# A change to a kernel

A Trainium2 kernel in raw Bass. Each change is traced through the code before it is run; then its result is given, and at the end why.

## The inputs

From the reference program:

~~~python
D_MODEL = 2048
BATCH = 1
SEQ = 256
DEPTH = 2
FFN_HIDDEN = ((8 * D_MODEL + 3 * 256 - 1) // (3 * 256)) * 256
SC_WIDTH = D_MODEL // 2
SC_KERNEL = 3
DN_HEADS = 8
DN_HEAD_DIM = 128
DN_WIDTH = DN_HEADS * DN_HEAD_DIM
DN_CONV = 4
DN_CHUNK = 64
HY_WIDTHS = [SC_WIDTH, SC_WIDTH, SC_WIDTH, 3 * DN_WIDTH, DN_WIDTH, DN_HEADS, DN_HEADS]
HY_COLS = sum(HY_WIDTHS)
NSA_HEADS = 16
NSA_KV_HEADS = 4
NSA_HEAD_DIM = 128
NSA_KV_WIDTH = NSA_KV_HEADS * NSA_HEAD_DIM
CMP_BLOCK = 32
CMP_STRIDE = 16
CMP_HIDDEN = 2 * NSA_HEAD_DIM
SEL_BLOCK = 64
N_SELECT = 16
WINDOW = 512
SEL_Q_BLOCK = 16
WIN_Q_BLOCK = 128
NSA_WIDTHS = [NSA_HEADS * NSA_HEAD_DIM] + [NSA_KV_WIDTH] * 6 + [3 * NSA_HEADS]
NSA_COLS = sum(NSA_WIDTHS)
ATTN_SCALE = NSA_HEAD_DIM ** -0.5
ROPE_THETA = 10000.0
LN_EPS = 1e-5
NORM_EPS = 1e-6
NEG_INF = -1e30
DEEPNORM_ALPHA = (2 * DEPTH) ** 0.25
DEEPNORM_BETA = (8 * DEPTH) ** -0.25
N_EVEN = (DEPTH + 1) // 2
N_ODD = DEPTH // 2
~~~

The reference program's inputs, by name, type and shape:

~~~text
x: float32 [1, 256, 2048]
positions: int32 [1, 256]
ln_mix_g: float32 [2, 2048]
ln_mix_b: float32 [2, 2048]
ln_ffn_g: float32 [2, 2048]
ln_ffn_b: float32 [2, 2048]
ffn_w_in: float32 [2, 2048, 11264]
ffn_w_out: float32 [2, 5632, 2048]
hy_w_in: float32 [1, 2048, 7184]
sc_conv_w: float32 [1, 3, 1024]
dn_conv_w: float32 [1, 4, 3072]
dn_a_log: float32 [1, 8]
dn_dt_bias: float32 [1, 8]
dn_norm_w: float32 [1, 128]
hy_w_out: float32 [1, 2048, 2048]
nsa_w_in: float32 [1, 2048, 5168]
cmp_pos_k: float32 [1, 32, 128]
cmp_w1_k: float32 [1, 4096, 256]
cmp_w2_k: float32 [1, 256, 128]
cmp_pos_v: float32 [1, 32, 128]
cmp_w1_v: float32 [1, 4096, 256]
cmp_w2_v: float32 [1, 256, 128]
nsa_w_out: float32 [1, 2048, 2048]
~~~

## The kernel

This version passes the check below. Parts that the changes do not touch are left out, as marked.

~~~python
from contextlib import ExitStack
import numpy as np
import concourse.bass as bass
from concourse import mybir
F32 = mybir.dt.float32
F32R = mybir.dt.float32r
I32 = mybir.dt.int32
ALU = mybir.AluOpType
ACT = mybir.ActivationFunctionType
AX = mybir.AxisListType
ds = bass.ds
P = 128
D = 2048
KT = D // P
SEQ = 256
NT = SEQ // P
# ... lines 17 to 25 left out
DH = 128
# ... lines 27 to 33 left out
SCALE = DH ** -0.5
# ... lines 35 to 44 left out
class Plan:
    def __init__(self):
        self.slab, self.chunk = {}, {}
# ... lines 48 to 53 left out
        ):
            self.slab[name], self.chunk[name] = s, c
            s, c = s + slabs, c + chunks
def trunk(nc, x_in, positions, ln_mix_g, ln_mix_b, ln_ffn_g, ln_ffn_b, ffn_w_in, ffn_w_out,
# ... lines 58 to 61 left out
    S, C = plan.slab, plan.chunk
    ctx = ExitStack()
    with ctx:
# ... lines 65 to 87 left out
        ones = sb("ones", [P, P])
        upper = sb("upper", [P, P])
# ... lines 90 to 97 left out
        eps_nm = sb("eps_nm", [P, 1])
        half_pi = sb("half_pi", [P, 1])
        sm = sb("sm", [P, 16, 16])
        misc_w = sb("misc_w", [P, 136])
# ... lines 102 to 108 left out
        qkvT = part(24 * SEQ, "p (f t) -> p f t", f=24)
# ... lines 110 to 112 left out
        v_tok = part(2048, "p (t h d) -> p t h d", t=NT, h=DNH)
        z_tok = part(2048, "p (t h d) -> p t h d", t=NT, h=DNH)
        vT = qkvT[:, 16:24, :]
        vT_flat = big[:, 16 * SEQ:24 * SEQ]
        gb_flat = gb[:, :, :].rearrange("p a n -> p (a n)")
        def dn_tile(n):
            base, m = (gb_flat, n) if n < 8 else (vT_flat, n - 8)
            return base[:, m * 512:(m + 1) * 512].rearrange("p (h d) -> p h d", h=4)
# ... lines 121 to 126 stand in the diff
        hid = yt_flat[:, 1024:2048].rearrange("p (t n) -> p t n", t=NT)
        used = 0
        qT = part(NH * SEQ, "p (h t) -> p h t", h=NH)
        ksT = part(2 * NG * SEQ, "p (b h t) -> p b h t", b=2, h=NG)
        gates_out = ksT[:, 0, 0, :]
        vs = part(2 * NT * 512, "p (b t n) -> p b t n", b=2, t=NT)
        kcT = part(2 * NG * SEQ, "p (b h t) -> p b h t", b=2, h=NG)
        kcmpT = part(64)
# ... lines 135 to 158 left out
        gates = sm[:, 8:14, :].rearrange("p a b -> p (a b)").rearrange("p (t n) -> p t n", t=NT)
# ... lines 160 to 172 left out
        sp_free = [sem(f"sp_free{n}") for n in range(4)]
        x_in_sem, small_in, nsa_in = sem("x_in_sem"), sem("small_in"), sem("nsa_in")
        gb_in, out_done = sem("gb_in"), sem("out_done")
        consts, pool_chain, x_scaled = sem("consts"), sem("pool_chain"), sem("x_scaled")
        dve, act_done = sem("dve"), sem("act_done")
        var_ready, std_ready, nmr_ready, x_normed = sem("var_ready"), sem("std_ready"), sem("nmr_ready"), sem("x_normed")
        xt_hi_ready, xt_lo_ready = sem("xt_hi_ready"), sem("xt_lo_ready")
        stage_free, silu_done = sem("stage_free"), sem("silu_done")
# ... lines 181 to 183 left out
        for_act, for_pe, from_act, gb_free = sem("for_act"), sem("for_pe"), sem("from_act"), sem("gb_free")
        block = ctx.enter_context(nc.Block())
        def pair(c):
            return bank[2 * (c % 2)], bank[2 * (c % 2) + 1]
        K, n_uses = {}, 0
        def uses(names):
            nonlocal n_uses
            for name in names:
                K[name] = n_uses
# ... lines 193 to 200 stand in the diff
                uses([("row", t, hh), ("beta", t, hh), ("kk", t, hh), ("kq", t, hh)])
            uses([("eT", t, hh) for hh in range(2)])
            for n in range(1, len(BLOCKS)):
                uses([("g", t, n, hh) for hh in range(2)])
                for hh in range(2):
                    uses([("x", t, n, hh)] + [("t", t, n, hh)] * (n < len(BLOCKS) - 1))
            if t:
                for hh in range(2):
                    uses([("ks", hh), ("qs", hh)])
            uses([("v", t, hh) for hh in range(2)])
            for hh in range(2):
                uses([("o", t, hh)] + [("s", hh)] * (t == 0))
            uses([("y", t, hh) for hh in range(2)])
        uses([("xT", 1, u) for u in range(8)])
        uses([("ffn", 0, n) for n in range(2 * FFN // CH)])
        uses([("xT", 2, u) for u in range(8)])
        uses([("gates",), ("kh",), ("kcmp",), ("kcmpT",), ("vh",), ("vcmp",)])
        uses([("kv", b, a) for b in range(2) for a in range(2)])
        for g in range(NG):
            uses([("q", 2 * g + a) for a in range(2)])
            for t in range(NT):
                uses([("c", g, t)] + [("s", g, t, b, k) for b in range(2) for k in range(t + 1)])
                uses([("cT", g, t)] + [("pT", g, t, b, k) for b in range(2) for k in range(t + 1)])
                uses([("co", g, t)] + [("po", g, t, b) for b in range(2)] + [("oT", g, t)])
        uses([("xT", 3, u) for u in range(8)])
        uses([("ffn", 1, n) for n in range(2 * FFN // CH)])
        def sp_bank(name):
            return bank[4 + K[name] % 4]
        def wait_sp(eng, name, i=None, per=0):
            eng.wait_ge(sp_ready[K[name] % 4], at(K[name] // 4 + 1, i, per // 4))
        def wait_sp_read(eng, name):
            eng.wait_ge(sp_free[K[name] % 4], K[name] // 4 + 1)
        chunk_end = {}
        for name, m in (("ba", 0), ("z0", 1), ("z1", 1), ("qkv", 6), ("sc", 6), ("ffn0", 22), ("gates", 0), ("kc", 1), ("vc", 1), ("w1", 2),
                        ("kv", 4), ("q", 4), ("ffn1", 22)):
            for n in range(m or 1):
                chunk_end[C[name] + n] = 2 * S[name] + (8 * (n + 1) if m else 2)
        FP, n_fp = {}, 0
        def hands(names):
            nonlocal n_fp
# ... lines 241 to 247 stand in the diff
            for n in range(1, len(BLOCKS)):
                hands([("m", t, n, hh) for hh in range(2)])
            hands([("rhs", t, hh) for hh in range(2)])
            hands([("on", t, hh) for hh in range(2)])
        @block.sync
        def _(sp):
            def slab(s, src, view, i=None, per=0):
# ... lines 255 to 261 left out
            def small(name, w):
                lo = w.shape[-1] - P
                slab(S[name], w[:, lo:lo + P].rearrange("(k p) n -> p k n", p=P),
                     lambda v: v.rearrange("p (k n) -> p k n", k=KT))
            def chunk(s, w, col, i=None, per=0):
                for quad in range(4):
                    slab(s + quad, cols(w, quad, col), as_in, i, per)
            def outer(name, w, n):
                with sp.Fori(0, n // 4) as i:
                    for j in range(4):
                        slab(S[name] + j, w[ds(i * 512 + j * P, P), :], lambda v: v, i, 4)
            def ffn(name, layer):
                w = ffn_w_in[layer]
                for j in range(2):
                    chunk(S[name] + 4 * j, w, slice(j * FFN, j * FFN + CH))
                with sp.Fori(0, 5) as i:
                    for n in range(4):
                        chunk(S[name] + 8 + 4 * n, w, ds(i * 2 * CH + (n // 2 + 1) * CH + (n % 2) * FFN, CH), i, 16)
# ... lines 280 to 283 left out
            for j in range(2):
                chunk(S[f"z{j}"], w, slice(6144 + j * CH, 6144 + (j + 1) * CH))
                if j == 0:
                    small("ba", w)
            with sp.Fori(0, 3) as i:
                for j in range(2):
                    chunk(S["qkv"] + 4 * j, w, ds(i * 2 * CH + 3 * SC + j * CH, CH), i, 8)
            for j in range(2):
                for n, lo in enumerate((SC, 2 * SC, 0)):
                    chunk(S["sc"] + 12 * j + 4 * n, w, slice(lo + j * CH, lo + (j + 1) * CH))
            outer("out0", hy_w_out[0], KT)
            ffn("ffn0", 0)
            if stop != "l0":
                w = nsa_w_in[0]
                for b, name in enumerate(("kc", "vc")):
                    chunk(S[name], w, slice(2048 + b * CH, 2048 + (b + 1) * CH))
                    if b == 0:
                        small("gates", w)
                for b, w1 in enumerate((cmp_w1_k, cmp_w1_v)):
                    for q in range(4):
                        slab(S["w1"] + 4 * b + q, w1[0][q * 1024:(q + 1) * 1024, :].rearrange("(l p) n -> p l n", p=P),
                             lambda v: v.rearrange("p (l n) -> p l n", l=8))
                for n in range(4):
                    chunk(S["kv"] + 4 * n, w, slice(3072 + n * CH, 3072 + (n + 1) * CH))
                for j in range(4):
                    chunk(S["q"] + 4 * j, w, slice(j * CH, (j + 1) * CH))
# ... lines 310 to 317 left out
        def _(pool):
# ... lines 319 to 321 left out
            def own(ins):
                count[0] += 1
                ins.then_inc(pool_chain, 1)
                pool.wait_ge(pool_chain, count[0])
# ... lines 326 to 340 left out
            pool.memset(eps_ln[:, :], LN_EPS).then_inc(consts, 1)
            pool.memset(eps_nm[:, :], NORM_EPS).then_inc(consts, 1)
            pool.memset(half_pi[:, :], float(np.pi / 2)).then_inc(consts, 1)
            pool.dma_start(misc_w[:, 0:96], dn_conv_w).then_inc(small_in, 16)
            pool.dma_start(misc_w[:, 96:120], sc_conv_w).then_inc(small_in, 16)
            pool.dma_start(norm_w, bcast(dn_norm_w[0], DH)).then_inc(small_in, 16)
            pool.dma_start(misc_w[:, 120:128], bcast(dn_a_log[0], DNH)).then_inc(small_in, 16)
            pool.dma_start(misc_w[:, 128:136], bcast(dn_dt_bias[0], DNH)).then_inc(small_in, 16)
            def layer_norm(n, g, b):
# ... lines 350 to 362 left out
                for t in range(NT):
                    own(pool.tensor_tensor(x[:, t, :], x[:, t, :], gb[:, 0, :], ALU.mult))
                    pool.tensor_tensor(x[:, t, :], x[:, t, :], gb[:, 1, :], ALU.add).then_inc(x_scaled, 1)
            layer_norm(0, ln_mix_g[0], ln_mix_b[0])
            if stop != "l0":
# ... lines 368 to 373 left out
                for t in range(NT):
                    pool.dma_start(misc_w[:, 64 + t:65 + t].bitcast(I32), positions[0][t * P:(t + 1) * P].rearrange("(p a) -> p a", a=1)).then_inc(nsa_in, 16)
                pool.dma_start(misc_w[0:NCG, 66:67].bitcast(I32), end_positions).then_inc(nsa_in, 16)
                pool.dma_start(misc_w[:, 0:64], bcast(inv_freq, DH // 2)).then_inc(nsa_in, 16)
# ... lines 378 to 393 left out
        def _(act):
            h_next = [0]
            def halves(count, i=None, per=0):
                for _ in range(count):
                    h = h_next[0]
                    if h >= 2 * total_slabs:
                        return
                    src, slot = half_of(h)
                    if h % 2 == 0:
                        act.wait_ge(slab_in[h // 2 % RAW_SLOTS], at(16 * (h // 2 // RAW_SLOTS + 1), i, 2 * per))
                    if h >= HL_SLOTS:
                        act.wait_ge(half_used, at(h - HL_SLOTS + 1, i, per))
                    act.activation(w_hi[:, slot, :], src, ACT.Copy).then_inc(w_hi_ready, 1)
                    h_next[0] += 1
# ... lines 408 to 428 left out
            def outer(name, n):
                src = outer_src(name)
                def split(kt, i=None):
                    act.wait_ge(half_used, at(2 * (S[name] + kt) - 6, i, 8))
                    col = kt if i is None else ds(i * 4 + kt, 1)
                    s_ = src[:, col, :]
                    act.activation(a_hi[:, kt % 4, :], s_, ACT.Copy).then_inc(a_hi_ready, 1)
# ... lines 436 to 443 left out
            def ln(n, last=False):
                def normalise(t):
                    act.wait_ge(nmr_ready, NT * n + t + 1)
                    m = 4 if t else 1
                    for c in range(m):
# ... lines 449 to 451 left out
                        act.activation(v, v, ACT.Identity, bias=nmr[:, t:t + 1], scale=rstd[:, t:t + 1]).then_inc(x_normed, 1)
                for t in range(NT):
                    act.wait_ge(var_ready, NT * n + t + 1)
                    act.activation(rstd[:, t:t + 1], mv[:, t, 1:2], ACT.Sqrt, bias=eps_ln[:, :]).then_inc(std_ready, 1)
# ... lines 456 to 459 left out
            def ffn(layer):
                c0, k0 = C[f"ffn{layer}"], K[("ffn", layer, 0)]
# ... lines 462 to 469 left out
                def put_hT(k, f, i=None):
                    for a in range(2):
# ... lines 472 to 474 left out
                        act.activation(dst, bank[4 + (k + a) % 4][:, :].rearrange("p (a t) -> p a t", a=2),
                                       ACT.Copy).then_inc(sp_free[(k + a) % 4], 1)
# ... lines 477 to 487 left out
                for a in range(2):
                    act.wait_ge(sp_free[(k0 + 20 + a) % 4], (k0 + 20 + a) // 4 + 1)
                outer(f"fout{layer}", FT)
            def last_cols(name, n):
                return sp_bank(name)[:, 0:SEQ].rearrange("p (t m) -> p t m", t=NT)[:, :, P - n:]
            halves(LEAD)
            split_xt(0)
            for j in range(2):
                if j:
                    halves(2)
                    c = C["ba"]
                    act.activation(ba_out, chunk_in(c)[0][:, 0:SEQ], ACT.Copy).then_inc(pair_free[c % 2], 1)
                halves(8)
                if j:
                    wait_sp(act, ("ba",))
                    act.activation(sm[:, 0:NT, :], last_cols(("ba",), 2 * DNH), ACT.Copy).then_inc(sp_free[K[("ba",)] % 4], 1)
                c = C[f"z{j}"]
# ... lines 505 to 508 left out
            def qkv_turn(i):
                for j in range(2):
                    halves(8, i, 16)
                    c = C["qkv"] + j
                    b = chunk_in(c, i, 1)
                    act.wait_ge(stage_free, at(j + 1, i, 2))
                    for n in range(2):
                        ins = act.activation(conv_in[:, j, 2 * n:2 * n + 2, :],
# ... lines 517 to 525 stand in the diff
                        act.wait_ge(stage_free, 7 + j)
                        for a in range(2):
# ... lines 528 to 569 stand in the diff
                   .then_inc(sp_free[K[name] % 4], 1)
            for hh in range(2):
                put(("ktok", hh), k_tok[:, 4 * hh:4 * hh + 4, :])
            for t in range(NT):
                for hh in range(2):
                    put(("vtok", t, hh), v_tok[:, t, 4 * hh:4 * hh + 4, :])
            n_ss = 10
            for t in range(NT):
                for hh in range(2):
                    wait_sp_read(act, ("row", t, hh))
                    dt_ = dn_tile(6 * hh)
                    done(act.activation(dt_, dt_, ACT.Exp))
                for n in range(1, len(BLOCKS)):
                    for hh in range(2):
                        put(("g", t, n, hh), dn_tile(6 * hh + 5))
                for hh in range(2):
                    put(("v", t, hh), dn_tile(6 * hh + 5))
                for hh in range(2):
                    n_ss += 1
                    act.wait_ge(for_act, n_ss)
                    done(act.activation(sm[:, 11, 4 * hh:4 * hh + 4], sm[:, 10, 4 * hh:4 * hh + 4], ACT.Sqrt,
                                        bias=eps_nm[:, :], scale=1.0 / DH))
# ... lines 592 to 602 left out
            def rotary_tables():
                act.wait_ge(for_act, 15)
                for r, n in ((slice(0, P), slice(0, 2)), (slice(0, NCG), slice(2, 3))):
# ... lines 606 to 610 left out
                    done(act.activation(cv[:, :, half_n:], turns[r, n, :], ACT.Sin, bias=half_pi[r], scale=-1.0))
            split_xt(2)
            for n, kv in enumerate(("kc", "vc")):
                if n:
                    halves(2)
                    c = C["gates"]
                    act.activation(gates_out, chunk_in(c)[0][:, 0:SEQ], ACT.Copy).then_inc(pair_free[c % 2], 1)
                halves(8)
                if n:
                    wait_sp(act, ("gates",))
                    act.activation(gates, last_cols(("gates",), 3 * NH), ACT.Sigmoid).then_inc(sp_free[K[("gates",)] % 4], 1)
                c = C[kv]
# ... lines 623 to 628 left out
            def put_hT(name):
                wait_sp(act, name)
                act.activation(cmp_hT[:, :, 0:NCG], sp_bank(name)[:, 0:128].rearrange("p (k n) -> p k n", k=2)[:, :, 0:NCG],
                               ACT.Copy).then_inc(sp_free[K[name] % 4], 1)
# ... lines 633 to 643 left out
            def rope_stage(c):
                b = chunk_in(c)
                act.wait_ge(for_act, n_for[0])
# ... lines 647 to 650 left out
            for n in range(4):
# ... lines 652 to 658 left out
                if n == 1:
                    name = ("vcmp",)
                    wait_sp(act, name)
                    act.activation(vcmp[0:NCMP], sp_bank(name)[0:NCMP, :].rearrange("p (g d) -> p g d", g=NG), ACT.Copy)\
                       .then_inc(sp_free[K[name] % 4], 1)
# ... lines 664 to 671 left out
            def from_dve():
                n_for[0] += 1
                act.wait_ge(for_act, n_for[0])
            def exps(g, t):
                kn = (t + 1) * P
# ... lines 677 to 688 left out
            def probs_T(g, t):
                name = ("cT", g, t)
                wait_sp(act, name)
                act.activation(pT_cmp[0:NCMP], sp_bank(name)[0:NCMP, :], ACT.Copy).then_inc(sp_free[K[name] % 4], 1)
                for b in range(2):
                    for k in range(t + 1):
                        name = ("pT", g, t, b, k)
                        wait_sp(act, name)
                        act.activation(pT_buf[b][:, k, :], sp_bank(name)[:, :], ACT.Copy).then_inc(sp_free[K[name] % 4], 1)
# ... lines 698 to 727 left out
        def _(dv):
            h_next = [0]
            n_own, n_pe, n_act = [0], [0], [0]
            def own(ins, i=None, per=0):
                n_own[0] += 1
                ins.then_inc(dve, 1)
                dv.wait_ge(dve, at(n_own[0], i, per))
            def to_act(ins):
                n_act[0] += 1
                ins.then_inc(for_act, 1)
            marks = [0]
            def mark():
                marks[0] += 1
                return dv.memset(sm[:, 0, marks[0] % 16:marks[0] % 16 + 1], 0.0)
            def to_pe(ins, name):
                n_pe[0] += 1
                assert FP[name] == n_pe[0]
                ins.then_inc(for_pe, 1)
            def halves(count, i=None, per=0):
                for _ in range(count):
                    h = h_next[0]
                    if h >= 2 * total_slabs:
                        return
                    src, slot = half_of(h)
                    dv.wait_ge(w_hi_ready, at(h + 1, i, per))
                    dv.tensor_tensor(w_lo[:, slot, :], src, w_hi[:, slot, :].bitcast(F32), ALU.subtract)\
                      .then_inc(w_lo_ready, 1)
                    h_next[0] += 1
# ... lines 756 to 767 left out
            def bc(ap, n):
                return ap.unsqueeze(1).to_broadcast([ap.shape[0], n, ap.shape[-1]])
            def over(ap, n):
                return ap.unsqueeze(2).to_broadcast([ap.shape[0], ap.shape[1], n])
            def split_xt(m):
                if m:
                    dv.wait_ge(gb_in, 48 * m)
                for q in range(4):
                    if m == 0:
                        dv.wait_ge(xt_hi_ready, q + 1)
                        for u in (2 * q, 2 * q + 1):
                            v = slice(2 * u, 2 * u + 2)
                            dv.tensor_tensor(xt_lo[:, v, :], sp_bank(("xT", m, u))[:, :].rearrange("p (a t) -> p a t", a=2),
                                             xt_hi[:, v, :].bitcast(F32), ALU.subtract).then_inc(sp_free[K[("xT", m, u)] % 4], 1)
                        mark().then_inc(xt_lo_ready, 1)
                        continue
                    for u in (2 * q, 2 * q + 1):
# ... lines 785 to 791 left out
                        ins.then_inc(sp_free[K[name] % 4], 1)
# ... lines 793 to 798 left out
            def outer(name, n):
                src = outer_src(name)
                def split(kt, i=None):
                    dv.wait_ge(a_hi_ready, at(A0[name] + kt + 1, i, 4))
                    col = kt if i is None else ds(i * 4 + kt, 1)
                    s_ = src[:, col, :]
# ... lines 805 to 814 left out
            def ln(n, last=False):
# ... lines 816 to 820 left out
                def add(t):
# ... lines 822 to 830 left out
                def scale(t):
# ... lines 832 to 836 left out
                def result(t):
                    for c in range(2):
                        v, w = x[:, t, c * D // 2:(c + 1) * D // 2], slice(c * D // 2, (c + 1) * D // 2)
                        own(dv.scalar_tensor_tensor(v, v, mv[:, t, 0:1], gb[:, 0, w], ALU.subtract, ALU.mult))
                        dv.scalar_tensor_tensor(v, v, rstd[:, t:t + 1], gb[:, 1, w], ALU.mult, ALU.add).then_inc(out_ready, 1)
                dv.wait_ge(first_whole, n + 1)
                add(0)
                moments(0)
                dv.wait_ge(half_used, 2 * (S[name] + (FT if n % 2 else KT)))
                add(1)
                scale(0)
# ... lines 848 to 851 left out
                scale(1)
                if last:
                    result(1)
            def ffn(layer):
                c0, k0 = C[f"ffn{layer}"], K[("ffn", layer, 0)]
# ... lines 857 to 874 left out
            dv.memset(sm[:, 15, :], 0.0).then_inc(stage_free, 2)
            halves(LEAD)
            split_xt(0)
            dv.wait_ge(consts, 3)
# ... lines 879 to 881 left out
            def conv(dst, src, w, taps, i=None, per=0):
                for tap in range(taps):
                    for f in range(4):
# ... lines 885 to 887 left out
                        else:
                            ins = dv.scalar_tensor_tensor(dst[:, f, tap:], src[:, f, 0:SEQ - tap], wv, dst[:, f, tap:],
                                                          ALU.mult, ALU.add)
                    if tap < taps - 1:
                        own(ins, i, per)
                ins.then_inc(stage_free, 1)
            def qkv_turn(i):
                for j in range(2):
                    halves(8, i, 16)
                    chunk_staged(C["qkv"] + j, i, 1)
                    def w(f, tap):
# ... lines 899 to 907 stand in the diff
                for a in range(2):
                    v = conv_in[:, j, 2 * a:2 * a + 2, :].rearrange("p f t -> p (f t)")
                    ins = dv.tensor_tensor(v, v, b[a][:, :], ALU.mult)
# ... lines 911 to 932 stand in the diff
            gc_, ngc, egc, nbe, beta, kdec = sm[:, 4, :], sm[:, 5, :], sm[:, 6, :], sm[:, 7, :], sm[:, 2, :], sm[:, 14, 8:16]
            own(dv.tensor_copy(gc_, b[:, 0:16]))
            own(dv.tensor_scalar(ngc, gc_, -1.0, None, ALU.mult))
            dv.tensor_tensor(kdec, b[:, 16:24], gc_[:, 0:8], ALU.subtract).then_inc(sp_free[K[name] % 4], 1)
            dv.wait_ge(sp_free[K[name] % 4], K[name] // 4 + 1)
            to_act(dv.tensor_copy(sm[:, 15, 0:8], kdec))
            dv.wait_ge(from_act, 6)
# ... lines 940 to 953 stand in the diff
            for t in range(NT):
                for hh in range(2):
                    wait_sp_read(dv, ("vtok", t, hh))
            n_from = [6]
            def sp_out(ins, name):
                ins.then_inc(sp_free[K[name] % 4], 1)
            def sp4(name):
                return sp_bank(name)[:, :].rearrange("p (h d) -> p h d", h=4)
            for t in range(NT):
                heads = [slice(8 * t + 4 * hh, 8 * t + 4 * hh + 4) for hh in range(2)]
                tiles = [[dn_tile(6 * hh + n) for n in range(6)] for hh in range(2)]
                for hh in range(2):
# ... lines 966 to 968 left out
                    dv.tensor_tensor(G, bc(upper[:, :], 4), over(g_[:, heads[hh]], P), ALU.mult)
                    to_pe(dv.tensor_tensor(T, bc(ident[:, :], 4), over(beta[:, heads[hh]], P), ALU.mult), ("rows", t, hh))
                for hh in range(2):
# ... lines 972 to 974 left out
                    for h in range(4):
                        n = 8 * t + 4 * hh + h
                        ins = dv.scalar_tensor_tensor(Dt[:, h, :], sp4(name)[:, h, :], ngc[:, n:n + 1], neg_lower[:, :], ALU.add, ALU.add)
                    sp_out(ins, name)
                    n_from[0] += 1
                    dv.wait_ge(from_act, n_from[0])
# ... lines 981 to 988 left out
                    own(dv.tensor_tensor(E, AT, bc(blk_mask[:, 0, :], 4), ALU.mult))
                    to_pe(dv.tensor_tensor(X, bc(ident[:, :], 4), E, ALU.subtract), ("m", t, 0, hh))
                for hh in range(2):
# ... lines 992 to 994 left out
                    sp_out(dv.tensor_tensor(T, bc(ident[:, :], 4), sp4(name), ALU.subtract), name)
                    to_pe(dv.tensor_tensor(E, AT, bc(blk_mask[:, 1, :], 4), ALU.mult), ("m", t, 1, hh))
                for n in range(1, len(BLOCKS)):
                    for hh in range(2):
                        Dt, AT, E, T, X, G = tiles[hh]
                        wait_sp(dv, ("x", t, n, hh))
                        if n < len(BLOCKS) - 1:
# ... lines 1002 to 1004 left out
                            to_pe(dv.tensor_tensor(E, AT, bc(blk_mask[:, n + 1, :], 4), ALU.mult), ("m", t, n + 1, hh))
                        else:
                            sp_out(dv.tensor_tensor(X, X, sp4(("x", t, n, hh)), ALU.subtract), ("x", t, n, hh))
                for hh in range(2):
                    Dt, AT, E, T, X, G = tiles[hh]
                    ins = dv.tensor_tensor(T, v_tok[:, t, 4 * hh:4 * hh + 4, :], over(beta[:, heads[hh]], DH), ALU.mult)
                    if t == 0:
                        to_pe(ins, ("rhs", t, hh))
                        continue
                    own(ins)
                    wait_sp(dv, ("ks", hh))
                    for h in range(4):
                        n = 8 * t + 4 * hh + h
                        ins = dv.scalar_tensor_tensor(T[:, h, :], sp4(("ks", hh))[:, h, :], nbe[:, n:n + 1], T[:, h, :], ALU.mult, ALU.add)
# ... lines 1019 to 1037 left out
                for hh in range(2):
                    Dt, AT, E, T, X, G = tiles[hh]
                    n_from[0] += 1
                    dv.wait_ge(from_act, n_from[0])
# ... lines 1042 to 1048 left out
            mark().then_inc(gb_free, 1)
# ... lines 1050 to 1052 left out
            mark().then_inc(gb_free, 1)
# ... lines 1054 to 1097 left out
            dv.wait_ge(from_act, 16)
# ... lines 1099 to 1112 left out
            kb = sp_bank(name)
# ... lines 1114 to 1119 left out
            dv.tensor_tensor(ra, ra, rb, ALU.add).then_inc(for_pe, 1)
            def rope(c):
                chunk_staged(c)
                for t in range(NT):
# ... lines 1124 to 1126 left out
                    dv.tensor_tensor(va, v, bc(cosb[:, t, :], 4), ALU.mult)
                    dv.tensor_tensor(vb[:, :, 0:hd], v[:, :, hd:DH], bc(sinb[:, t, 0:hd], 4), ALU.mult)
                    ins = dv.tensor_tensor(vb[:, :, hd:DH], v[:, :, 0:hd], bc(sinb[:, t, hd:DH], 4), ALU.mult)
                to_act(ins)
                dv.wait_ge(for_act, n_act[0])
                dv.tensor_tensor(rope_a, rope_a, rope_b, ALU.add).then_inc(for_pe, 1)
            def put_T(k, dst):
                for a in range(2):
                    dv.wait_ge(sp_ready[(k + a) % 4], (k + a) // 4 + 1)
                    dv.tensor_copy(dst(a), bank[4 + (k + a) % 4][:, :].rearrange("p (h t) -> p h t", h=2)).then_inc(sp_free[(k + a) % 4], 1)
            for b in range(2):
                halves(8)
                if b == 0:
                    name = ("kcmpT",)
                    wait_sp(dv, name)
                    sp_out(dv.tensor_copy(kcmpT[:, 0:NCG], sp_bank(name)[:, 0:NCG]), name)
                rope(C["kv"] + 2 * b)
                halves(8)
                put_T(K[("kv", b, 0)], lambda a: ksT[:, b, 2 * a:2 * a + 2, :])
            wait_sp_read(dv, ("gates",))
            nmax, sums, cf = sm[:, 4, :], sm[:, 5, :], sm[:, 6, :]
# ... lines 1148 to 1150 left out
            def scores(g, t):
                kn = (t + 1) * P
# ... lines 1153 to 1156 left out
                v = sp_bank(name)[:, 0:HPG * NCMP].rearrange("p (h n) -> p h n", h=HPG)
                sp_out(dv.scalar_tensor_tensor(sc_cmp, v, SCALE, bc(neg_cmp[:, t, :], HPG), ALU.mult, ALU.add), name)
                wait_sp_read(dv, name)
                to_act(dv.tensor_reduce(nmax[:, 0:4], sc_cmp, AX.X, ALU.max, negate=True))
                for b in range(2):
                    v = sc_buf[b][:, 0:HPG * kn].rearrange("p (h n) -> p h n", h=HPG)
                    hp = HPG // (t + 1)
                    for k in range(t + 1):
                        name = ("s", g, t, b, k)
                        wait_sp(dv, name)
                        mask = neg_upper.rearrange("p a n -> p (a n)")[:, SEQ - kn:SEQ]
                        sp_out(dv.scalar_tensor_tensor(v[:, hp * k:hp * k + hp, :], sp_bank(name)[:, :].rearrange("p (h n) -> p h n", h=hp),
                                                       SCALE, bc(mask, hp), ALU.mult, ALU.add), name)
# ... lines 1170 to 1179 stand in the diff
                own(dv.tensor_tensor(cf[:, 0:12].rearrange("p (b h) -> p b h", b=3), cf[:, 0:12].rearrange("p (b h) -> p b h", b=3),
                                     gate_v[:, t, 4 * g:4 * g + 4, :].rearrange("p h b -> p b h"), ALU.mult))
            def branches(g, t):
                if g or t:
                    wait_sp(dv, ("oT", *before(g, t)))
                for b, name in enumerate((("co", g, t), ("po", g, t, 0), ("po", g, t, 1))):
                    wait_sp(dv, name)
                    for h in range(HPG):
# ... lines 1188 to 1190 left out
                        else:
                            ins = dv.scalar_tensor_tensor(o_buf[:, h, :], sp4(name)[:, h, :], w, o_buf[:, h, :], ALU.mult, ALU.add)
                    sp_out(ins, name)
                    wait_sp_read(dv, name)
                mark().then_inc(for_pe, 1)
            halves(8)
            rope(C["q"])
            for g in range(NG):
                n = 1 if g < NG - 1 else 0
                halves(n)
# ... lines 1201 to 1212 stand in the diff
                branches(g, 1)
                if n:
                    rope(C["q"] + g + 1)
            mark().then_inc(gb_free, 1)
            outer("out1", KT)
            ln(2)
            split_xt(3)
            mark().then_inc(gb_free, 1)
# ... lines 1221 to 1223 left out
        def _(pe):
            n_pe = [0]
            def sp_use(name, i=None, per=0):
                k = K[name]
                if k >= 4:
                    pe.wait_ge(sp_free[k % 4], at(k // 4, i, per // 4))
                return bank[4 + k % 4]
            def sp_done(ins, name):
                ins.then_inc(sp_ready[K[name] % 4], 1)
            def handed(name):
                pe.wait_ge(for_pe, FP[name])
# ... lines 1235 to 1240 left out
            def xT(m):
# ... lines 1242 to 1244 left out
                for u in range(8):
# ... lines 1246 to 1248 left out
                    b = sp_use(name)
# ... lines 1250 to 1253 left out
                    sp_done(ins, name)
            def slab_in_chunk(s, quad, b, by_token, i, per, m, after):
                if m is not None:
                    pe.wait_ge(xt_lo_ready, 4 * m + quad + 1)
                for hf in range(2):
# ... lines 1259 to 1274 left out
                    if 2 * quad + hf + 1 in (after or {}):
                        after[2 * quad + hf + 1]()
            def chunk(s, c, by_token, i=None, per=0, between=None, m=None, after=None):
                if c >= 2:
                    pe.wait_ge(pair_free[c % 2], at(c // 2, i, per // 2))
                b = pair(c)
                if between:
                    after = {2: between}
                for quad in range(4):
                    slab_in_chunk(s, quad, b, by_token, i, 4 * per, m, after)
# ... lines 1285 to 1297 left out
            def small_T(name, c, src):
# ... lines 1299 to 1302 left out
                sp_done(ins, (name,))
            def outer(name, n, layer):
                for b in range(4):
                    last = max(k for k in ks_before[name] if k % 4 == b)
                    pe.wait_ge(sp_free[b], last // 4 + 1)
# ... lines 1308 to 1310 left out
                def tile(kt, tokens, i=None):
                    pe.wait_ge(a_lo_ready, at(A0[name] + kt + 1, i, 4))
                    for hf in range(2):
                        h = 2 * (S[name] + kt) + hf
# ... lines 1315 to 1337 left out
            def ffn(layer):
                s0, c0 = S[f"ffn{layer}"], C[f"ffn{layer}"]
                n_hid = layer * (FFN // CH)
                def hidden_T(pair_no, n_h, i=None):
                    pe.wait_ge(hid_ready, at(n_h, i, 2))
                    for a in range(2):
                        name = ("ffn", layer, 2 * pair_no + a)
                        b = sp_use(name, i, 4)
# ... lines 1346 to 1349 left out
                        sp_done(ins, name)
                for n in range(2):
                    chunk(s0 + 4 * n, c0 + n, True, m=None if n else 2 * layer + 1)
                with pe.Fori(0, 5) as i:
                    for n in range(2):
                        chunk(s0 + 8 + 8 * n, c0 + 2 + 2 * n, True, i, 4, lambda: hidden_T(n, n_hid + n + 1, i))
                        chunk(s0 + 12 + 8 * n, c0 + 3 + 2 * n, True, i, 4)
                hidden_T(10, n_hid + 11)
                outer(f"fout{layer}", FT, layer)
            order = {"out0": ("y", 1, 1), "fout0": ("ffn", 0, 21), "out1": ("oT", NG - 1, NT - 1), "fout1": ("ffn", 1, 21)}
            ks_before = {n: range(K[last] + 1) for n, last in order.items()}
            chunks_before = {"out0": C["ffn0"], "fout0": C["kc"], "out1": C["ffn1"], "fout1": C["fout1"]}
            xT(0)
            chunk(S["z0"], C["z0"], True, m=0)
            small(S["ba"], C["ba"])
            chunk(S["z1"], C["z1"], True, between=lambda: small_T("ba", C["ba"], ba_out))
# ... lines 1366 to 1383 stand in the diff
                    ins = pe.transpose(b[0:rows, h * P:(h + 1) * P], src, ident[:, :])
                sp_done(ins, name)
            for hh in range(2):
                transposes(("ktok", hh), [qkvT[:, 8 + 4 * hh + h, 0:P] for h in range(4)])
            for t in range(NT):
                for hh in range(2):
                    transposes(("vtok", t, hh), [vT[:, 4 * hh + h, t * P:(t + 1) * P] for h in range(4)])
            def by_head(name, lhs, rhs):
                b = sp_use(name)
                for h in range(4):
                    ins = pe.matmul(b[:, h * P:(h + 1) * P], lhs(h), rhs(h), start=True, stop=True)
                sp_done(ins, name)
            def flat(tile):
                return tile.rearrange("p h d -> p (h d)")
            for t in range(NT):
                v = slice(t * P, (t + 1) * P)
                tiles = [[dn_tile(6 * hh + n) for n in range(6)] for hh in range(2)]
                for hh in range(2):
                    _, _, _, T, _, G = tiles[hh]
                    handed(("rows", t, hh))
                    for name, m in (("row", G), ("beta", T)):
                        b = sp_use((name, t, hh))
                        sp_done(pe.matmul(b[:, :], ones[:, :], flat(m), start=True, stop=True), (name, t, hh))
                    by_head(("kk", t, hh), lambda h: qkvT[:, 8 + 4 * hh + h, v], lambda h: qkvT[:, 8 + 4 * hh + h, v])
                    by_head(("kq", t, hh), lambda h: qkvT[:, 8 + 4 * hh + h, v], lambda h: qkvT[:, 4 * hh + h, v])
                for hh in range(2):
                    handed(("m", t, 0, hh))
                    transposes(("eT", t, hh), [tiles[hh][2][:, h, :] for h in range(4)])
                for n in range(1, len(BLOCKS)):
                    for hh in range(2):
                        _, _, E, T, X, G = tiles[hh]
                        handed(("m", t, n, hh))
# ... lines 1416 to 1422 left out
                if t:
                    for hh in range(2):
                        wait_sp_read(pe, ("s", hh))
                        by_head(("ks", hh), lambda h: qkvT[:, 8 + 4 * hh + h, v], lambda h: state[:, 4 * hh + h, :])
                        by_head(("qs", hh), lambda h: qkvT[:, 4 * hh + h, v], lambda h: state[:, 4 * hh + h, :])
                for hh in range(2):
                    _, _, E, T, X, G = tiles[hh]
                    handed(("rhs", t, hh))
# ... lines 1431 to 1437 left out
                for hh in range(2):
                    handed(("on", t, hh))
# ... lines 1440 to 1446 left out
            chunk(S["kc"], C["kc"], False, m=2)
            small(S["gates"], C["gates"])
# ... lines 1449 to 1523 left out
            def scores(g, t):
# ... lines 1525 to 1533 left out
                kn = (t + 1) * P
# ... lines 1535 to 1542 left out
            def probs_T(g, t):
                nonlocal n_fpe, n_fa
                kn = (t + 1) * P
# ... lines 1546 to 1548 left out
                for br in range(2):
                    pe.wait_ge(from_act, n_fa + 2 + br)
# ... lines 1551 to 1626 left out
~~~

## The check

Each version is built for the chip and then run in the instruction-level simulator with its race detector on. The run must end, and the outputs must be finite and agree with the reference within bounds. A version can fail by a data race, a semaphore race, a deadlock, NaN or inf, wrong values, a read of memory that it has not written, or a refusal by the build. The simulator fills memory that was never written with NaN and refuses most reads of bytes that still belong to an earlier tile.

## Change 1, to the kernel above

~~~diff
--- before.py
+++ after.py
@@ -121,6 +121,7 @@
         conv_in = gb_flat[:, 0:2048].rearrange("p (a f t) -> p a f t", a=2, f=4)
         conv_out = gb_flat[:, 2048:3072].rearrange("p (f t) -> p f t", f=4)
         ba_out = gb_flat[:, 0:SEQ]
+        norm_sq, norm_q = dn_tile(6), dn_tile(7)
         hT = big[:, 0:FT * SEQ].rearrange("p (f t) -> p f t", f=FT)
         yt_flat = yt[:, :, :].rearrange("p a t -> p (a t)")
         sg = yt_flat[:, 0:1024].rearrange("p (t n) -> p t n", t=NT)
@@ -193,8 +194,8 @@
                 n_uses += 1
         uses([("xT", 0, u) for u in range(8)])
         uses([("ba",)])
+        uses([("norm", u) for u in range(8)])
         uses([("gc",)])
-        uses([("norm", u) for u in range(8)])
         uses([("ktok", hh) for hh in range(2)] + [("vtok", t, hh) for t in range(NT) for hh in range(2)])
         for t in range(NT):
             for hh in range(2):
@@ -241,7 +242,7 @@
             for name in names:
                 n_fp += 1
                 FP[name] = n_fp
-        hands([("g",)] + [("kn",)])
+        hands([("g",)])
         for t in range(NT):
             hands([("rows", t, hh) for hh in range(2)])
             hands([("m", t, 0, hh) for hh in range(2)])
@@ -517,9 +518,43 @@
                                              b[n][:, :].rearrange("p (f t) -> p f t", f=2), ACT.Copy)
                     ins.then_inc(pair_free[c % 2], 1)
             loop_over(3, 16, qkv_turn)
+            n_from = [0]
+            def done(ins):
+                n_from[0] += 1
+                ins.then_inc(from_act, 1)
+            def square(u):
+                act.activation(norm_sq, qkvT[:, 2 * u:2 * u + 2, :].rearrange("p f (a t) -> p (f a) t", a=2),
+                               ACT.Square).then_inc(act_done, 1)
+            def norm(u):
+                wait_sp(act, ("norm", u))
+                if u:
+                    act.wait_ge(for_act, u)
+                act.activation(norm_q, sp_bank(("norm", u))[:, :].rearrange("p (h d) -> p h d", h=4),
+                               ACT.Sqrt, bias=eps_nm[:, :]).then_inc(sp_free[K[("norm", u)] % 4], 1)
+            act.wait_ge(consts, 3)
+            soft, expA = sm[:, 9, :], misc_w[:, 120:128]
             for j in range(2):
                 for n in range(3):
-                    halves(8)
+                    m = 3 * j + n
+                    if m == 0:
+                        halves(8)
+                    elif m < 5:
+                        act.wait_ge(silu_done, m)
+                        square(2 * m - 2)
+                        halves(4)
+                        norm(2 * m - 2)
+                        square(2 * m - 1)
+                        halves(3)
+                        norm(2 * m - 1)
+                        halves(1)
+                    else:
+                        halves(3)
+                        act.wait_ge(for_act, 9)
+                        done(act.activation(soft, sm[:, 8, :], ACT.Exp, scale=-1.0))
+                        act.wait_ge(from_act, n_from[0])
+                        done(act.activation(soft, soft, ACT.Ln, bias=1.0))
+                        done(act.activation(expA, expA, ACT.Exp))
+                        halves(5)
                     if n == 0:
                         c = C["sc"] + 3 * j
                         b = chunk_in(c)
@@ -528,42 +563,13 @@
                             ins = act.activation(conv_in[:, j, 2 * a:2 * a + 2, :],
                                                  b[a][:, :].rearrange("p (f t) -> p f t", f=2), ACT.Copy)
                         ins.then_inc(pair_free[c % 2], 1)
-                    m = 3 * j + n
                     act.wait_ge(stage_free, m + 3)
                     act.activation(qkvT[:, 4 * m:4 * m + 4, :], qkvT[:, 4 * m:4 * m + 4, :], ACT.Silu).then_inc(silu_done, 1)
-            act.wait_ge(consts, 3)
-            n_from = [0]
-            def done(ins):
-                n_from[0] += 1
-                ins.then_inc(from_act, 1)
-            soft, expA = sm[:, 9, :], misc_w[:, 120:128]
-            act.wait_ge(for_act, 1)
-            done(act.activation(soft, sm[:, 8, :], ACT.Exp, scale=-1.0))
-            act.wait_ge(from_act, n_from[0])
-            done(act.activation(soft, soft, ACT.Ln, bias=1.0))
-            done(act.activation(expA, expA, ACT.Exp))
-            act.wait_ge(for_act, 2)
+            act.wait_ge(for_act, 10)
             done(act.activation(sm[:, 6, :], sm[:, 4, :], ACT.Exp))
             done(act.activation(sm[:, 14, 8:16], sm[:, 14, 8:16], ACT.Exp))
             wait_sp_read(act, ("ba",))
             done(act.activation(sm[:, 2, :].rearrange("p (t h) -> p t h", t=NT), sm[:, 0:2, 0:8], ACT.Sigmoid))
-            act.wait_ge(silu_done, 6)
-            def square(u):
-                if u >= 2:
-                    wait_sp(act, ("norm", u - 2))
-                act.activation(dn_tile(u % 2), qkvT[:, 2 * u:2 * u + 2, :].rearrange("p f (a t) -> p (f a) t", a=2),
-                               ACT.Square).then_inc(act_done, 1)
-            def norm(u):
-                wait_sp(act, ("norm", u))
-                if u >= 2:
-                    act.wait_ge(for_act, 2 + u - 1)
-                act.activation(dn_tile(2 + u % 2), sp_bank(("norm", u))[:, :].rearrange("p (h d) -> p h d", h=4),
-                               ACT.Sqrt, bias=eps_nm[:, :]).then_inc(sp_free[K[("norm", u)] % 4], 1)
-            for u in range(8):
-                square(u)
-                if u:
-                    norm(u - 1)
-            norm(7)
             def put(name, dst, n=512):
                 wait_sp(act, name)
                 act.activation(dst, sp_bank(name)[:, 0:n].rearrange("p (h d) -> p h d", h=4), ACT.Copy)\
@@ -899,9 +905,27 @@
                         return misc_w[:, ds(i * 32 + 16 * j + 4 * f + tap, 1)]
                     conv(qkvT[:, ds(i * 8 + 4 * j, 4), :], conv_in[:, j, :, :], w, DNK, i, 6)
             loop_over(3, 16, qkv_turn, per_own=6)
+            s_, abs_, g_ = sm[:, 15, :], sm[:, 8, :], sm[:, 3, :]
+            def th(ap):
+                return ap.rearrange("p (t h) -> p t h", t=NT)
+            def unit(u):
+                name = ("norm", u)
+                wait_sp_read(dv, name)
+                r = norm_q.rearrange("p h d -> p (h d)")
+                v = qkvT[:, 2 * u:2 * u + 2, :].rearrange("p f t -> p (f t)")
+                own(dv.reciprocal(r, r))
+                to_act(dv.scalar_tensor_tensor(v, r, SCALE if u < 4 else 1.0, v, ALU.mult, ALU.mult))
+            def halves_and_units(m):
+                halves(5)
+                unit(2 * m - 2)
+                halves(3)
+                unit(2 * m - 1)
             for j in range(2):
-                halves(8)
-                halves(8)
+                if j:
+                    halves_and_units(3)
+                else:
+                    halves(8)
+                halves_and_units(3 * j + 1)
                 c = C["sc"] + 3 * j
                 chunk_staged(c)
                 b = chunk_in(c + 1)
@@ -911,22 +935,23 @@
                 ins.then_inc(pair_free[(c + 1) % 2], 1)
                 dv.wait_ge(pair_free[(c + 1) % 2], (c + 1) // 2 + 1)
                 conv(conv_out, conv_in[:, j, :, :], lambda f, tap: misc_w[:, 96 + 3 * (4 * j + f) + tap:97 + 3 * (4 * j + f) + tap], SCK)
-                halves(8)
+                if j == 0:
+                    halves_and_units(2)
+                else:
+                    wait_sp_read(dv, ("ba",))
+                    own(dv.tensor_tensor(th(s_), sm[:, 0:2, 8:16], bc(misc_w[:, 128:136], NT), ALU.add))
+                    to_act(dv.scalar_tensor_tensor(abs_, s_, -1.0, s_, ALU.mult, ALU.max))
+                    halves(4)
+                    dv.wait_ge(from_act, 3)
+                    own(dv.scalar_tensor_tensor(s_, s_, 0.0, sm[:, 9, :], ALU.max, ALU.add))
+                    to_pe(dv.scalar_tensor_tensor(th(g_), th(s_), -1.0, bc(misc_w[:, 120:128], NT), ALU.mult, ALU.mult), ("g",))
+                    halves(4)
                 dv.wait_ge(stage_free, 9 + j)
                 b = chunk_in(c + 2)
                 for a in range(2):
                     v = conv_out[:, 2 * a:2 * a + 2, :].rearrange("p f t -> p (f t)")
                     ins = dv.tensor_tensor(yt[:, 4 * j + 2 * a:4 * j + 2 * a + 2, :].rearrange("p f t -> p (f t)"), v, b[a][:, :], ALU.mult)
                 ins.then_inc(pair_free[(c + 2) % 2], 1)
-            s_, abs_, g_ = sm[:, 15, :], sm[:, 8, :], sm[:, 3, :]
-            def th(ap):
-                return ap.rearrange("p (t h) -> p t h", t=NT)
-            wait_sp_read(dv, ("ba",))
-            own(dv.tensor_tensor(th(s_), sm[:, 0:2, 8:16], bc(misc_w[:, 128:136], NT), ALU.add))
-            to_act(dv.scalar_tensor_tensor(abs_, s_, -1.0, s_, ALU.mult, ALU.max))
-            dv.wait_ge(from_act, 3)
-            own(dv.scalar_tensor_tensor(s_, s_, 0.0, sm[:, 9, :], ALU.max, ALU.add))
-            to_pe(dv.scalar_tensor_tensor(th(g_), th(s_), -1.0, bc(misc_w[:, 120:128], NT), ALU.mult, ALU.mult), ("g",))
             name = ("gc",)
             wait_sp(dv, name)
             b = sp_bank(name)
@@ -940,14 +965,6 @@
             own(dv.scalar_tensor_tensor(nbe, egc, -1.0, beta, ALU.mult, ALU.mult))
             zf = z_tok.rearrange("p t h d -> p (t h) d")
             own(dv.tensor_tensor(zf, zf, bc(norm_w, NT * DNH), ALU.mult))
-            for u in range(8):
-                name = ("norm", u)
-                wait_sp_read(dv, name)
-                r = dn_tile(2 + u % 2).rearrange("p h d -> p (h d)")
-                v = qkvT[:, 2 * u:2 * u + 2, :].rearrange("p f t -> p (f t)")
-                own(dv.reciprocal(r, r))
-                to_act(dv.scalar_tensor_tensor(v, r, SCALE if u < 4 else 1.0, v, ALU.mult, ALU.mult))
-            to_pe(mark(), ("kn",))
             for hh in range(2):
                 wait_sp_read(dv, ("ktok", hh))
             own(dv.tensor_tensor(k_tok, k_tok, over(kdec, DH), ALU.mult))
@@ -1170,10 +1187,11 @@
                     for k in range(t + 1):
                         wait_sp_read(dv, ("s", g, t, b, k))
                     to_act(dv.tensor_reduce(nmax[:, 4 + 4 * b:8 + 4 * b], v, AX.X, ALU.max, negate=True))
-            def weights(g, t):
+            def masked(g, t):
                 n_from[0] += 1
                 dv.wait_ge(from_act, n_from[0])
                 dv.tensor_tensor(sc_cmp, sc_cmp, bc(ok_cmp[:, t, :], HPG), ALU.mult).then_inc(for_pe, 1)
+            def weights(g, t):
                 n_from[0] += 2
                 dv.wait_ge(from_act, n_from[0])
                 own(dv.reciprocal(cf[:, 0:12], sums[:, 0:12]))
@@ -1201,12 +1219,14 @@
                 put_T(K[("q", 2 * g)], lambda a: qT[:, 4 * g + 2 * a:4 * g + 2 * a + 2, :])
                 halves(2 * n)
                 scores(g, 0)
+                masked(g, 0)
                 halves(n)
                 weights(g, 0)
                 halves(n)
                 branches(g, 0)
                 halves(n)
                 scores(g, 1)
+                masked(g, 1)
                 halves(n)
                 weights(g, 1)
                 halves(n)
@@ -1366,18 +1386,26 @@
             with pe.Fori(0, 3) as i:
                 for j in range(2):
                     chunk(S["qkv"] + 4 * j, C["qkv"] + j, False, i, 2)
-            for n in range(6):
-                chunk(S["sc"] + 4 * n, C["sc"] + n, False)
-            handed(("g",))
-            b = sp_use(("gc",))
-            pe.matmul(b[:, 0:16], upper[:, :], sm[:, 3, :], start=True, stop=True)
-            sp_done(pe.matmul(b[:, 16:24], ones[:, :], sm[:, 3, 0:8], start=True, stop=True), ("gc",))
-            for u in range(8):
+            def squares_sum(u):
                 pe.wait_ge(act_done, u + 1)
                 name = ("norm", u)
                 b = sp_use(name)
-                sp_done(pe.matmul(b[:, :], ones[:, :], dn_tile(u % 2).rearrange("p h d -> p (h d)"), start=True, stop=True), name)
-            handed(("kn",))
+                sp_done(pe.matmul(b[:, :], ones[:, :], norm_sq.rearrange("p h d -> p (h d)"), start=True, stop=True), name)
+            def decays():
+                handed(("g",))
+                b = sp_use(("gc",))
+                pe.matmul(b[:, 0:16], upper[:, :], sm[:, 3, :], start=True, stop=True)
+                sp_done(pe.matmul(b[:, 16:24], ones[:, :], sm[:, 3, 0:8], start=True, stop=True), ("gc",))
+            for n in range(6):
+                if n == 0:
+                    after = None
+                elif n < 5:
+                    after = {3: lambda: squares_sum(2 * n - 2), 6: lambda: squares_sum(2 * n - 1)}
+                else:
+                    after = {5: decays}
+                chunk(S["sc"] + 4 * n, C["sc"] + n, False, after=after)
+            pe.wait_ge(for_act, 8)
+            pe.wait_ge(silu_done, 6)
             def transposes(name, srcs, rows=P):
                 b = sp_use(name)
                 for h, src in enumerate(srcs):
~~~

### Trace

1. The diff in order.
 - Names `norm_sq = dn_tile(6)` and `norm_q = dn_tile(7)` in `gb_flat`.
 - The `uses` order becomes ba, norm×8, gc.
 - `("kn",)` leaves `hands`.
 - ACT: square/norm and the softplus steps move into the six sc turns, with literal `for_act` waits 9 and 10; the old norm loop is removed.
 - DVE: `unit(u)` is interleaved with `halves`; the softplus moves to the turn n=2, j=1; the old loop and the kn mark are removed.
 - DVE attention: `masked` is split out of `weights` and called right after `scores`.
 - PE: `squares_sum` and `decays` run as `after` hooks in the sc chunks; the kn wait becomes `for_act` 8 plus `silu_done` 6.

2. Space of the new tiles. `dn_tile(6)` is `gb_flat[3072:3584]` and `dn_tile(7)` is `[3584:4096]`. `conv_in` is 0:2048, `conv_out` is 2048:3072, `ba_out` is 0:256. None of these overlap the new tiles. The old tiles 0 to 3 would have hit `conv_in`; these do not. `gb_free` is first raised after the head loops, so a gb load gated on it comes later; the pool's wait itself is in left-out lines.

3. Bank numbers. xT takes K 0–7, ba 8, norm 9–16, gc 17, ktok 18 as before. PE issues norm 0..7 in chunks 1..4 and gc in chunk 5, which is the K order. norm0 is K=9, bank 5, and waits `sp_free[1]` ≥ 2 (K=1, 5). norm4 is K=13 and waits ≥ 3, given by norm0's ACT read. gc is K=17 and waits ≥ 4 (1, 5, 9, 13); DVE then waits ≥ 5 after its own read. The ba waits ask `sp_free[0]` ≥ 3; norm3 (K=12) may have raised it to 4, but it could only do so after ba's increment, because its `sp_use` waits 3. The count stays unambiguous.

4. Does a hook break the accumulation in the open chunk? `sp_bank` gives banks 4–7 and `pair` gives 0–3. The Trainium skill's PSUM page says a starting matmul clears bits only over its own bank and quadrants, so the chunk's partial sums stand.

5. Single buffering of `norm_sq`. Square(2m-2) follows norm(2m-3), which did `wait_sp` on PE's matmul over the previous square. Square(2m-1) follows norm(2m-2) likewise. Each overwrite is behind the PE read. For PE, `act_done` ≥ u+1 counts squares only, all by ACT.

6. Single buffering of `norm_q`. `if u: act.wait_ge(for_act, u)`: unit(u-1) is the u-th `to_act`, since units now come before abs (9) and kdec (10). Norm 7 waits 7, so unit 6 has read the tile. DVE reads after `wait_sp_read`, and reciprocal is `own`ed before the multiply. Later head tiles reuse 6 and 7; DVE passed unit 7 by then, which implies the last PE read of `norm_sq`.

7. qkvT. Turn m waits `silu_done` ≥ m, covering group m-1, and squares rows 4m-4..4m-1. For m=1 that is rows 0–3, for m=4 rows 12–15. Unit u rewrites rows 2u, 2u+1 after norm(u), which follows PE, which follows square(u). SiLU of a later group touches other rows. PE then waits `for_act` ≥ 8 for all eight units and `silu_done` ≥ 6 for the v rows. Only DVE raises `for_act`, so 8 means unit 7.

8. Is there a cycle at m=1? With worst case LEAD equal to HL_SLOTS, ACT's i-th half (i from 1) needs PE use of 8+i halves. ACT issues square(0), then halves 1–4, needing use to 12. PE stops after three halves for `act_done` 1, already coming, then reaches six. ACT norm(0) needs PE past hook 3; square(1); halves 5–7 need use to 15. PE at hook 6 needs `act_done` 2, already issued before half 5. DVE does halves 1–5 then unit(0); the fifth follows square(1), which does not wait on DVE. Norm(1) needs `for_act` 1, unit(0): available. ACT then issues half 8, and DVE's halves 6–8 finish, then unit(1). No cycle. Smaller LEAD only loosens ACT, and PE's first six halves are covered by LEAD plus five.

9. Other m. PE chunk 3 needs chunk 1's pair, freed by DVE after turn 1's units; chunk 4 needs chunk 2's, freed after turn 2's units; chunks 2 and 5 need ACT's copies at m=0 and m=3. Each lies in a turn already finished. DVE's turn 1 units use norms of chunk 1, whose start needs only earlier pairs.

10. m=5. ACT halves(3), then `for_act` 9. DVE after turn 4 issues abs with no need of turn-5 halves. ACT raises `from_act` 1, 2, 3; DVE halves(4), needing the fourth half, which ACT issues after those. PE stops at hook 5; the fourth half needs use of at most 44, and PE reaches 45. DVE then gets `from_act` 3 and hands g. The final four follow. Halves per turn: ACT 4+3+1 and 3+5, DVE 5+3 and 4+4, all 8.

11. Counters downstream. `for_act` still totals 10 and `n_ss = 10` holds; `from_act` reaches 6 before kdec's successor as before. g is FP 1, and the `to_pe` assert matches since kn is gone from both sides. A later `n_fpe` base is initialised in left-out lines, untouched by the diff; printed lines do not show it stale.

12. Late binding of `lambda: squares_sum(2 * n - 2)`: the hooks are called inside the same iteration's `chunk`, so n is current. `chunk` passes `after` through when `between` is None. `after=None` is handled by `(after or {})`.

13. Operands. The `consts` wait of 3 now precedes the first Sqrt with `eps_nm`. `expA` in `misc_w` is read after `for_act` 9, from a DVE that had already used the small tensors. `ba` in `sm[:, 0:2]` must survive until the Sigmoid: the `mark` memsets in row 0 ran in `split_xt(0)`, and the next printed one follows the Sigmoid.

14. `masked`. `n_from` goes up by one there and by two in `weights`, the same sum and order; `for_pe` order is unchanged because `halves` raises neither. Could its earlier wait starve PE of `w_lo`? `scores` has already issued all its `to_act` increments, and the waited value is ACT's first exp. The ACT and PE schedules there are partly left out; the printed lines show no dependence of that exp on the later single half.

15. Weighing. Semaphore numbers, tiles and banks agree on every traced turn. The riskiest new access is ACT's overwrite of `norm_q`, closed by `act.wait_ge(for_act, u)`. Residual doubt lies in hidden `for_pe` bases and the attention schedule. The forecast is that the version passes.

Verdict before the run: it passes the check (chance of passing: 84 in 100).

### Result

The version passed the check.

## Why change 1 passed

A near version failed with a data race:

~~~text
RaceCondition: Single-core race (core 0)
READ(big_57) without proper synchronization with prior op WRITE(big_57) which is Activation instruction #172, but this READ is only synchronized with Activation instructions through #171.
Prior Instruction I-1368 : ACT Activation wait:S[stage_free]>=8 out=[dt.float32@big_57_set+5120:[[12288, 128], [1, 1024]]] in=[dt.float32@big_57_set+5120:[[12288, 128], [1, 1024]], 0, 1, 0] func=ActivationFunctionType.Silu  update:S[silu_done]++1
[cut]
~~~

From that version to this one:

~~~diff
--- before.py
+++ after.py
@@ -243,5 +243,5 @@
                 n_fp += 1
                 FP[name] = n_fp
-        hands([("kn",), ("g",)])
+        hands([("g",)])
         for t in range(NT):
             hands([("rows", t, hh) for hh in range(2)])
@@ -939,5 +939,4 @@
                     halves_and_units(2)
                 else:
-                    to_pe(mark(), ("kn",))
                     wait_sp_read(dv, ("ba",))
                     own(dv.tensor_tensor(th(s_), sm[:, 0:2, 8:16], bc(misc_w[:, 128:136], NT), ALU.add))
@@ -1406,5 +1405,6 @@
                     after = {5: decays}
                 chunk(S["sc"] + 4 * n, C["sc"] + n, False, after=after)
-            handed(("kn",))
+            pe.wait_ge(for_act, 8)
+            pe.wait_ge(silu_done, 6)
             def transposes(name, srcs, rows=P):
                 b = sp_use(name)
~~~

The easiest place to break is PE's gate before the `vtok` transposes. They read `vT`, rows 16 to 23 of `qkvT`, after ACT applies SiLU there. `pe.wait_ge(for_act, 8)` covers the q and k rows that the eight units rescale. It cannot cover the last SiLU, since ACT issues that SiLU in turn m=5, after all that unit 7 waits for. `pe.wait_ge(silu_done, 6)` does: each of the six SiLUs raises `silu_done` once.

The near version had only `handed(("kn",))`, raised by a DVE mark at the start of turn m=5, before that turn's SiLU was bound to be done. Its message names that SiLU: offset 5120 is 20 × 256, length 1024, so rows 20 to 23, and `stage_free` ≥ 8 is m + 3 with m = 5. The reader is not named; likely it is a `("vtok", t, 1)` transpose. Before the change, ACT waited `silu_done` 6 ahead of every square, so the old mark carried that order.

The removed mark also wrote row 0 of `sm`, which holds `ba` until ACT's Sigmoid. In the near version it could zero a live value (no wrong value was shown: the run ended at the race). The passing version has neither fault. The rule, an ordered wait between ACT's write and the read, comes from the message.

On a chip. No chip run of this version is shown, and a pass in the simulator leaves that open.

The trace in hindsight. The forecast was right. Step 7 decided it, pairing `for_act` 8 with "`silu_done` ≥ 6 for the v rows", although step 15 ranked the `norm_q` overwrite as riskier. Recounted: norm at K 9 to 16, gc at 17 waiting 4; eight units plus abs and the kdec copy give `for_act` 10; at m=5 the fourth half needs at most 44 used and PE reaches 45. Step 13 saw that marks write row 0 of `sm`. Steps 11 and 14 rested partly on left-out lines for the `for_pe` base and the attention schedule, step 8 on the unprinted `LEAD` and `HL_SLOTS`, and step 2 on the pool's wait. The pass settles these doubts for the simulator only.

To carry over. When a late handoff is replaced by one raised earlier, list every write the old chain ordered before the reader, including those on another engine that the new signal never follows. Check too that the signalling instruction's own scratch write misses live data.
